# A change to a kernel

A Trainium2 kernel in Tile. Each change is traced through the code before it is run; then its result is given, and at the end why.

## The inputs

From the reference program:

~~~python
D_MODEL = 1024
BATCH = 1
SEQ = 256
DEPTH = 2
HEAD_DIM = 64
GDN_WIDTH = 3 * D_MODEL // 8
CONV_WIDTH = D_MODEL // 4
FOX_WIDTH = D_MODEL - GDN_WIDTH - CONV_WIDTH
MIX_WIDTH = GDN_WIDTH + CONV_WIDTH + FOX_WIDTH
GDN_HEADS = GDN_WIDTH // HEAD_DIM
FOX_HEADS = FOX_WIDTH // HEAD_DIM
GDN_SHORT_CONV = 4
GDN_CHUNK = 64
CONV_KERNEL = 31
FOX_BLOCK = 128
FFN_DENSE = ((8 * D_MODEL // 3 + 127) // 128) * 128
N_EXPERTS = 8
TOP_K = 2
FFN_EXPERT = 7 * D_MODEL // 2
MOE_BLOCK = 128
N_DENSE = (DEPTH + 1) // 2
N_MOE = DEPTH // 2
DEEPNORM_ALPHA = (2 * DEPTH) ** 0.25
DEEPNORM_BETA = (8 * DEPTH) ** -0.25
LN_EPS = 1e-5
NORM_EPS = 1e-6
IN_SIZES = (GDN_WIDTH, GDN_WIDTH, GDN_WIDTH, GDN_HEADS, GDN_HEADS, GDN_WIDTH,
            2 * CONV_WIDTH,
            FOX_WIDTH, FOX_WIDTH, FOX_WIDTH, FOX_HEADS)
IN_COLS = sum(IN_SIZES)
CHUNK = 64
WINDOW = 128
WIN_CHUNKS = WINDOW // CHUNK
BAND = (WIN_CHUNKS + 1) * CHUNK
ATTN_WIDTH = D_MODEL // 2
LRU_WIDTH = D_MODEL
def setup_inputs(seed=0):
    out = dict(first_inputs(seed))
    for name, value in second_inputs(seed + 1).items():
        if name != "x":
            out[name + "_2"] = value
    return out
def setup_inputs(seed=0):
    import zlib
    import numpy as np
    out = dict(_drawn_inputs(seed))
    spreads = {}
    factors = {'gdn_norm_w': 3.478,
     'cnv_dw_b': 3.565,
     'cnv_ln_g': 3.551,
     'cnv_ln_b': 7.442,
     'gate_bias_2': 3.543,
     'attn_sinks_2': 23.894,
     'lru_ba_2': 8.0,
     'lru_bx_2': 4.388,
     'mem_norm_2': 8.0,
     'conv_b_2': 2.873,
     'ffn2_norm_2': 4.315}
    for name, (base, spread) in spreads.items():
        noise = np.random.default_rng([zlib.crc32(name.encode()), seed]).standard_normal(out[name].shape)
        drawn = base * np.exp(spread * noise) if base else spread * noise
        out[name] = jnp.asarray(drawn.astype(out[name].dtype))
    for name, factor in factors.items():
        out[name] = (out[name] * factor).astype(out[name].dtype)
    return out
~~~

## The kernel

This version passes the check below. Parts that the changes do not touch are left out, as marked.

~~~python
import math
from itertools import chain
from contextlib import ExitStack
import numpy as np
import concourse.bass as bass
import concourse.tile as tile
from concourse import mybir
F32 = mybir.dt.float32
F32R = mybir.dt.float32r
BF16 = mybir.dt.bfloat16
I32 = mybir.dt.int32
AF = mybir.ActivationFunctionType
ALU = mybir.AluOpType
AX = mybir.AxisListType
PSUM = bass.MemoryType.PSUM
T = 256
D = 1024
KD = 8
FF = 2816
KF = 22
FE = 3584
NE = 8
ALPHA = 4.0 ** 0.25
CH = 2048
NEG = -1.0e30
LEVELS = (16, 32)
# ... lines 27 to 29 left out
    same = (j // 64) == (c // 64)
# ... lines 31 to 74 left out
C_OFF, C_ARR = _consts()
C_N = C_OFF["mL"][0]
C_F = (C_ARR.shape[1] - C_N) // 128
MASKS = ("mL", "mA", "mC") + tuple(f"M{b}" for b in LEVELS) + tuple(f"M_same{b}" for b in LEVELS + (64,))
def _cols(v):
    return np.ascontiguousarray(np.asarray(v).reshape(-1, 128).T)
# ... lines 81 to 93 left out
        rows[f"sbias{l}"] = np.concatenate([g("gdn_dt_bias")[l], z6, g("fox_f_bias")[l]])
        rows[f"alog{l}"] = np.concatenate([g("gdn_a_log")[l], z6, z6])
        for n in ("ffn1_norm", "mix_norm", "gate_bias", "conv_b", "lru_ba", "lru_bx", "lru_lambda",
                  "mem_norm", "ffn2_norm"):
            cols[f"{n}_2{l}"] = _cols(g(n + "_2")[l])
        cols[f"cw2{l}"] = g("conv_w_2")[l].reshape(4, 8, 128).transpose(2, 1, 0).reshape(128, 32)
        rows[f"sinks{l}"] = g("attn_sinks_2")[l]
    cols["final_norm"] = _cols(g("final_norm_2"))
    rows["sgn"] = np.concatenate([np.ones(6), -np.ones(12)]).astype(np.float32)
    return cols, rows
def _pack(d, axis):
    offs, arrs, o = {}, [], 0
    for k, v in d.items():
        n = v.shape[-1]
        offs[k] = (o, n)
        arrs.append(v)
        o += n
    return offs, np.ascontiguousarray(np.concatenate(arrs, axis))
_SHAPES = {
    'mix_scale': (2, 1024), 'gdn_conv_w': (2, 4, 1152), 'gdn_a_log': (2, 6), 'gdn_dt_bias': (2, 6),
    'gdn_norm_w': (2, 64), 'cnv_dw_w': (2, 31, 256), 'cnv_dw_b': (2, 256), 'cnv_ln_g': (2, 256),
    'cnv_ln_b': (2, 256), 'fox_f_bias': (2, 6), 'ln_mix_g': (2, 1024), 'ln_mix_b': (2, 1024),
    'ln_ffn_g': (2, 1024), 'ln_ffn_b': (2, 1024), 'ffn1_norm_2': (2, 1024), 'mix_norm_2': (2, 1024),
    'gate_bias_2': (2, 3072), 'attn_sinks_2': (2, 8), 'conv_w_2': (2, 4, 1024), 'conv_b_2': (2, 1024),
    'lru_ba_2': (2, 1024), 'lru_bx_2': (2, 1024), 'lru_lambda_2': (2, 1024), 'mem_norm_2': (2, 1024),
    'ffn2_norm_2': (2, 1024), 'final_norm_2': (1024,),
}
_z = {k: np.zeros(s, np.float32) for k, s in _SHAPES.items()}
_c, _r = _params(_z)
P_OFF, _pa = _pack(_c, 1)
R_OFF, _ra = _pack(_r, 0)
P_N, R_N = _pa.shape[1], _ra.shape[0]
SMALL = {
    'x': (128, KD, T), 'mem': (128, KD, T), 'cst': C_ARR.shape, 'pc': (128, P_N), 'pr': (1, R_N),
    'wrt': (128, KD, NE), 'lru': (2, 2, 128, 8, 64),
}
STREAM = {
    's1': 2 * D * 3218 + 2 * D * D + 3 * D * FF,
    'sm': NE * 3 * D * FE,
    's2': 2 * (D * 6400 + 512 * D + D * D + 512 * D + D * D + D * D + 6 * D * FF),
}
RAW = 4
NG2 = 12
CS = 1024
FIRST = 768
NHL = 4
LATE = 1
MORE = 2
AHEAD = 2
FREE = 1
PRE = 4
FILL = dict(s='c'*4,g='c'*7)
WHOLE = 'wwwwwpppwww'
PG = 2
UNITS = {'b1': (), 'b2': ((0,0),), 'b3': (), 'b4': ()}
SETUP = (2, 5)
NU = {'br': 32, 'm': 16, 'w': 18}
PSB = {'mm': 3, 'sm': 2, 'fx': 2, 'st': 1}
QPERM = [0, 4, 1, 5, 2, 6, 3, 7]
class K:
    def __init__(self, tc, nc, a, ctx):
        self.tc, self.nc, self.a, self.ctx = tc, nc, a, ctx
        self.log = {s: [] for s in STREAM}
        self.pos = {s: 0 for s in STREAM}
        self.cur = None
        ep = lambda **kw: ctx.enter_context(tc.tile_pool(**kw))
        self.base = ep(name="base", bufs=1)
        self.wp = ep(name="wp", bufs=1)
        dram = ep(name="dram", bufs=1, space=bass.MemoryType.DRAM)
        self.kv = [dram.tile([128, KD, T], F32, name=f"kv{l}") for l in range(2)]
        self.kvdone, self.later = [[], []], []
        self.pm = ep(name="pm", bufs=1, space=PSUM)
        self.ph = None
        self.more, self.nraw, self.apart, self.early = 0, 0, False, []
        self.lazy, self.nlazy, self.pin, self.free = None, 0, False, 0
    def act(self, out, in_, func, bias=0.0, scale=1.0, **kw):
        if func == AF.Copy:
            return self.nc.scalar.activation(out, in_, func, scale=scale, **kw)
        return self.nc.scalar.activation(out, in_, func, bias=bias, scale=scale, **kw)
    def tt(self, out, a, b, op):
        return self.nc.vector.tensor_tensor(out=out, in0=a, in1=b, op=op)
    def ts(self, out, a, s1, op0, s2=None, op1=None):
        if op1 is None:
            return self.nc.vector.tensor_scalar(out=out, in0=a, scalar1=s1, scalar2=None, op0=op0)
        return self.nc.vector.tensor_scalar(out=out, in0=a, scalar1=s1, scalar2=s2, op0=op0, op1=op1)
    def stt(self, out, a, s, b, op0, op1):
        return self.nc.vector.scalar_tensor_tensor(out=out, in0=a, scalar=s, in1=b, op0=op0, op1=op1)
    def mm(self, out, l, r, start, stop, **kw):
        return self.nc.tensor.matmul(out, lhsT=l, rhs=r, start=start, stop=stop, skip_group_check=True, **kw)
    def mm3(self, out, lp, rp, start, stop):
        (lh, ll), (rh, rl) = lp, rp
        self.mm(out, lh, rh, start, False)
        self.mm(out, lh, rl, False, False)
        self.mm(out, ll, rh, False, stop)
    def tr(self, out, in_):
        n = in_.shape[0]
        return self.nc.tensor.transpose(out, in_, self.c("ident")[:n, :n])
    def split(self, h, l, src, scale=None):
        if scale is None:
            return (self.act(h, src, AF.Copy),
                    self.tt(l, src, h.bitcast(F32), ALU.subtract))
        return (self.act(h, src, AF.Copy, scale=scale),
                self.stt(l, src, scale, h.bitcast(F32), ALU.mult, ALU.subtract))
    def c(self, n):
        o, w = C_OFF[n]
        return self.cst[:, o:o + w]
    def p(self, n, i=None):
        o, w = P_OFF[n]
        return self.pc[:, o:o + w] if i is None else self.pc[:, o + i:o + i + 1]
    def r(self, n):
        o, w = R_OFF[n]
        return self.pr[:, o:o + w]
    def setup(self):
        nc, a = self.nc, self.a
        self.pc = self.base.tile([128, P_N], F32, name="pc")
        self.pr = self.base.tile([128, R_N], F32, name="pr")
        self.cst = self.base.tile([128, C_N], F32, name="cst")
        self.wrt = self.base.tile([128, KD, NE], F32, name="wrt")
        self.ready, self.done, self.once = 0, False, False
    def setup2(self):
# ... lines 214 to 217 left out
        if self.ready == 1:
            ld(out=self.pc, in_=a['pc'])
            self.gch = []
            for l in range(2):
                t = self.base.tile([128, 36], F32, name=f"gch{l}")
# ... lines 223 to 231 left out
        t = self.base.tile([128, len(MASKS), 128], BF16, name="mkb")
        nc.gpsimd.tensor_copy(out=t, in_=f[:, :len(MASKS)])
        self.masks = {n: t[:, i] for i, n in enumerate(MASKS)}
        sel = self.base.tile([128, 512], F32R, name="selt")
        keep(self.act(sel, f[:, len(MASKS):].rearrange("p a b -> p (a b)"), AF.Copy))
        self.selc = sel[:, :18]
        self.selq = sel[:, 128:].rearrange("p (i c) -> p i c", i=3)
    def setup3(self):
# ... lines 240 to 246 left out
        self.identb = self.base.tile([128, 128], BF16, name="identb")
        keep(nc.vector.tensor_copy(out=self.identb, in_=self.c("ident")))
        w = lambda n, m: self.base.tile([128, m], F32, name=n)
# ... lines 250 to 269 left out
    def run_pieces(self, st, pieces, pre=None, whole=False):
        i = 0
        while i < len(pieces):
            n, j = 0, i
            while j < len(pieces) and n + pieces[j][4] <= (FIRST if pre and not i else CH):
                n += pieces[j][4]
                j += 1
# ... lines 277 to 288 left out
            while i < j:
# ... lines 290 to 293 left out
                hi = self.wp.tile([128, CS], F32R, name="hi", tag="hi", bufs=NHL)
                lo = self.wp.tile([128, CS], F32R, name="lo", tag="lo", bufs=NHL)
# ... lines 296 to 307 left out
    def preload(self, st, pieces, m):
        i = 0
        for _ in range(m):
            n, j = 0, i
            while j < len(pieces) and n + pieces[j][4] <= CH:
                n += pieces[j][4]
                j += 1
            self.early.append((pieces[i:j], self.load_chunk(st, pieces[i:j], n)))
            i = j
    def raw(self):
        if self.more and self.apart:
            return self.ph.tile([128, CH], F32, name="raw2", tag="raw2", bufs=self.more)
        if self.more:
            self.nraw += 1
            if self.nraw % (RAW + self.more) == 0 or self.nraw % (RAW + self.more) > RAW:
                return self.ph.tile([128, CH], F32, name="raw2", tag="raw2", bufs=self.more)
        return self.wp.tile([128, CH], F32, name="raw", tag="raw", bufs=RAW)
    def load_chunk(self, st, pieces, n):
        off = self.pos[st]
        self.pos[st] += 128 * n
        self.log[st].append((tuple(pieces), off, n))
        raw = self.raw()
        src = self.a[st][off:off + 128 * n].rearrange("(p n) -> p n", p=128)
        self.nc.sync.dma_start(out=raw[:, :n], in_=src)
        return raw
    def bank(self, tag="mm", shape=(2, 256), dt=F32):
        return self.pm.tile([128] + list(shape), dt, name="ps_" + tag, tag=tag, bufs=PSB[tag])
    def sb(self, shape, name, dt=F32, bufs=1):
        return self.ph.tile([128] + list(shape), dt, name=name, tag=name, bufs=bufs)
    def projS(self, *args, **kw):
        for _ in self.projG(*args, **kw):
            pass
    def projG(self, st, groups, K_, rhs, evict, korder=None, hook=None, pre=None, pin=False, whole=None):
# ... lines 341 to 344 left out
        self.pin, self.free = self.lazy is not None, FREE
        for g in groups:
            banks = [self.bank('mm' if j < PSB['mm'] else 'fx') for j in range((len(g) + 1) // 2)]
            for n, k in enumerate(order):
                for j in range(len(g)):
                    if pin:
                        self.pin, self.free = m % (CS // 128) == 0, 0
# ... lines 352 to 355 left out
                    if whole is not None:
                        self.mm(banks[j // 2][:, j % 2], lp, whole[:, k], (n == 0 and (j % 2 == 0)), (n == K_ - 1))
                        if m % 4 == 0 and (n, j) != (K_ - 1, len(g) - 1):
                            yield
                        continue
                    if j == 0:
                        rp = rhs(k)
                    self.mm3(banks[j // 2][:, j % 2], lp, rp, start=(n == 0 and (j % 2 == 0)), stop=(n == K_ - 1))
                    if m % (CS // 128) == 0 and (n, j) != (K_ - 1, len(g) - 1):
                        yield
            if not pin:
                self.pin, self.lazy = False, None
            self.mem_evict()
            if hook:
                hook()
            for j in range(0, len(g), 2):
                n = min(2, len(g) - j)
                evict(i0 + j, n, banks[j // 2][:, :n])
            i0 += len(g)
            yield
    def pieces(self, groups, order):
        return [(n, ix, k * 128, c0, 128) for g in groups for k in order for (n, ix, c0) in g]
    def projM(self, *args, **kw):
        for _ in self.projMG(*args, **kw):
            pass
# ... lines 381 to 403 left out
    def stats(self, n, mean, late_=LATE, st=None):
        st = self.bank("st", shape=(2, 2)) if st is None else st
        keep = {}
        def mms(c, src, start, stop):
            for t in range(2):
                self.mm(st[:, t, c:c + 1], src[:, t * 128:t * 128 + 128], self.c("one"), start=start and t == 0, stop=stop)
        def add(c, z):
            late, last = c >= max(1, n - late_), c == n - 1
            whole = last and not late
            if mean:
# ... lines 414 to 419 left out
                else:
                    acc = keep.get('za')
                    if acc is None:
                        acc = keep['za'] = self.base.tile([128, T], F32, name="sz", tag="sz", bufs=1)
# ... lines 424 to 427 left out
            if c == 0:
                keep['q'] = self.base.tile([128, T], F32, name="sq", tag="sq", bufs=1)
# ... lines 430 to 442 left out
    def rstd(self, var, name, o=None):
        if o is None:
            o = self.small([2], name + "_r")
        self.nc.gpsimd.tensor_tensor(out=o, in0=var, in1=self.c("mhalf"), op=ALU.pow)
        return o
    def small(self, shape, name, dt=F32, bufs=2):
        return self.base.tile([128] + list(shape), dt, name=name, tag=name, bufs=bufs)
    def ln_finish(self, st, n, eps):
        m = self.small([2, 2], "ln_m")
        self.ts(m, st[:, :2, :2], 1.0 / n, ALU.mult)
        v = self.small([2], "ln_v")
        self.tt(v, m[:, :, 0], m[:, :, 0], ALU.mult)
        self.tt(v, m[:, :, 1], v, ALU.subtract)
        self.ts(v, v, 0.0, ALU.max, eps, ALU.add)
        r = self.rstd(v, "ln")
        mr = self.small([2], "ln_mr")
        self.stt(mr, m[:, :, 0], -1.0, r, ALU.mult, ALU.mult)
        b = self.bank("sm")
        for i, col in enumerate((r, mr)):
            for t in range(2):
                self.mm(b[:, i, t * 128:t * 128 + 128], col[:, t:t + 1].to_broadcast([128, 128]), self.c("ident"),
                        start=(i == 0 and t == 0), stop=True)
        return b
    def rms_finish(self, st, n=D, out=None):
        v = self.small([2], "rms_v")
        self.ts(v, st[:, :2, 1], 1.0 / n, ALU.mult, 1e-6, ALU.add)
        r = self.rstd(v, "rms", out and out[1])
        b = self.bank("sm", shape=(T,))
        for t in range(2):
            self.mm(b[:, t * 128:t * 128 + 128], r[:, t:t + 1].to_broadcast([128, 128]), self.c("ident"),
                    start=(t == 0), stop=True)
        R = out[0] if out else self.small([T], "R", bufs=2)
        self.act(R, b, AF.Copy)
        return R, r
    def new_x(self, name):
        return self.base.tile([128, KD, T], F32, name=name, tag="xz", bufs=2)
    def new_hl(self):
        h = self.base.tile([128, KD, T], F32R, name="xh", tag="xh", bufs=1)
        l = self.base.tile([128, KD, T], F32R, name="xl", tag="xl", bufs=1)
        return h, l
    def tmp(self, name="tmp", shape=(T,), dt=F32):
        return self.base.tile([128] + list(shape), dt, name=name, tag="tmp", bufs=8)
    def xhl(self, k):
        while self.lazy and self.nlazy < min(KD, k + AHEAD):
            self.lazy(self.nlazy)
            self.nlazy += 1
        return self.xh[:, k], self.xl[:, k]
    def phase(self):
        return self.tc.tile_pool(name="phase", bufs=1)
    def ffn(self, st, n1, n3, n2, idx, evict, rms=None, mid=None, mid2=None):
        box = {}
        h = self.ph.tile([128, KF, T], F32R, name="ffh", tag="ffh", bufs=1)
        l = self.ph.tile([128, KF, T], F32R, name="ffl", tag="ffl", bufs=1)
        def ev(i, n, ps):
            f = i // 2
            R = box.get('R')
            if R is not None:
                ab = self.sb([2, T], "ffab", bufs=3)
                self.tt(ab, ps, R[:, None, :].to_broadcast([128, 2, T]), ALU.mult)
            else:
                ab = ps
            s = self.tmp("ffs")
            self.act(s, ab[:, 0], AF.Silu)
            self.tt(s, s, ab[:, 1], ALU.mult)
            self.split(h[:, f], l[:, f], s)
        def rhs(k):
            pair = self.xhl(k)
            if rms and k == KD - 1 and not box:
                box['R'] = rms()
            return pair
# ... lines 513 to 523 left out
    def up_groups(self, n1, n3, idx):
        g0 = PSB['mm'] + PSB['fx']
        fs = [list(range(g0))] + [[f] for f in range(g0, KF)]
        return [[(n, idx, f * 128) for f in g for n in (n1, n3)] for g in fs]
    def resid_ln(self):
        z = self.new_x("z")
        st, add = self.stats(KD, True)
        x = self.x
        def ev(c0, n, ps):
            for i in range(n):
                c = c0 + i
                self.stt(z[:, c], x[:, c], ALPHA, ps[:, i], ALU.mult, ALU.add)
                add(c, z[:, c])
        return z, st, ev
    def ln_apply(self, z, b, gname, bname, hl=True, gain=None):
        x = self.new_x("x")
        h, l = self.new_hl() if hl else (None, None)
        st, add = self.stats(KD, False) if gain else (None, None)
        def chunk(c):
            t1 = self.tmp()
            self.tt(t1, z[:, c], b[:, 0], ALU.mult)
            self.tt(t1, t1, b[:, 1], ALU.add)
            self.act(x[:, c], t1, AF.Identity, bias=self.p(bname, c), scale=self.p(gname, c))
            if hl:
                self.split(h[:, c], l[:, c], x[:, c], self.p(gain, c) if gain else None)
            if gain:
                add(c, x[:, c])
        self.lazy, self.nlazy = chunk, 0
        self.x, self.xh, self.xl = x, h, l
        return st
    def ffn_block1(self, l):
        with self.phase() as self.ph:
            z, st, ev = self.resid_ln()
            self.ffn('s1', 'ffn_w1', 'ffn_w3', 'ffn_w2', l, ev, mid=self.mem_stats,
                     mid2=(lambda: self.mem_load('b2')) if UNITS['b2'] else None)
            b = self.ln_finish(st, D, 1e-5)
            self.ln_apply(z, b, f"ln_ffn_g{l}", f"ln_ffn_b{l}")
            self.mem_units('b2')
    def resid_rms(self, scale, gain):
        z = self.new_x("z")
# ... lines 564 to 566 left out
        def ev(c0, n, ps):
            for i in range(n):
                c = c0 + i
                self.stt(z[:, c], ps[:, i], scale, x[:, c], ALU.mult, ALU.add)
                add(c, z[:, c])
                if gain:
                    self.split(h[:, c], l[:, c], z[:, c], self.p(gain, c))
        return z, st, h, l, ev
    def softmax_T(self, segs, sink=None, scale=1.0):
        ns = len(segs)
        m = self.small([2], "fmx", bufs=4)
        sm = self.small([2], "fsum", bufs=4)
        pp = self.ph.tile([128, 2, T], F32, name="fp", tag="fp", bufs=2)
# ... lines 580 to 599 left out
        sT = self.ph.tile([128, 4, 128], F32, name="fpT", tag="fpT", bufs=3)
# ... lines 601 to 606 left out
    def mixer1(self, l, first=False):
        with self.phase() as self.ph:
            self._mixer1(l, first)
    def _mixer1(self, l, first):
        nc = self.nc
        x = self.x
        W = 'w_in'
# ... lines 614 to 620 left out
        G = self.sb([5, T], "G")
# ... lines 622 to 644 left out
            def rhs(k):
                if k in SETUP:
                    self.setup2()
                return self.xhl(k)
        def start():
            self.projS('s1', [kq], KD, rhs, ev_qkv(0), pre=pre)
        a1 = self.small([2, 18], "a1", bufs=1)
        bc = lambda r: r[:, None, :].to_broadcast([128, 2, 18])
        def ev_v(t, ps):
            self.act(fv[:, t], ps[:, :384], AF.Copy)
            self.tt(a1[:, t], ps[:, 384:402], self.r(f"sbias{l}"), ALU.add)
# ... lines 656 to 668 left out
        def evict(i0, n, ps):
            if i0 < 3:
                ev_qkv(6)(i0, n, ps)
            else:
                ev_rest(i0 - 3, n, ps)
# ... lines 674 to 676 left out
        def parts():
            yield from self.projMG('s1', 'w_in_v', l, 0, 402, KD, pair, ev_v, "fx", whole=x if WHOLE[0] == 'w' else None)
            i0 = 0
            for i, gr in enumerate(cl):
                yield from self.projG('s1', [gr], KD, pair, lambda j, n, ps, i0=i0: evict(i0 + j, n, ps),
                                      whole=x if WHOLE[1 + i] == 'w' else None)
                i0 += len(gr)
        stream = parts()
        conv = self.conv_taps(l, uu)
        def fill(p):
            for n in p:
                if n == 'c':
                    next(stream, None)
                else:
                    for _ in range(int(n)):
                        next(conv, None)
# ... lines 693 to 736 left out
        groups = [[('w_out', l, c * 128) for c in range(0, 6)]] + [[('w_out', l, c * 128)] for c in range(6, 8)]
        at = 'b1' if l == 0 else 'b3'
        self.mem_load(at)
        self.projS('s1', groups, KD, lambda k: (mh[:, k], ml[:, k]), ev, korder=order)
        if l == 1:
            self.routed = self.route(z, *st)
            self.mem_units(at)
            return
        b = self.ln_finish(st, D, 1e-5)
        self.ln_apply(z, b, f"ln_mix_g{l}", f"ln_mix_b{l}")
        self.mem_units(at)
    def g1(self, name):
        return self.ph.tile([128, 3, 128], F32, name=name, tag="g1", bufs=6)
    def g2(self, name, shape=(3, T)):
        return self.ph.tile([128] + list(shape), F32, name=name, tag="g2", bufs=NG2)
    def rows_r(self, src, ps_rows):
        n = src.shape[2]
        rx = self.ph.tile([128, 2, 128], F32, name="rx", tag="rx", bufs=1)
        self.nc.gpsimd.memset(rx, 0.0)
        hi = rx[:, :, 0:n]
        hr = self.small([2, 12], "rxh", F32R, bufs=1)
        self.act(hr[:, :, :n], src, AF.Copy)
        self.nc.vector.tensor_copy(out=hi, in_=hr[:, :, :n].bitcast(F32))
        self.tt(rx[:, :, 32:32 + n], src, hi, ALU.subtract)
        for t in range(2):
            self.tr(ps_rows[:, t], rx[:, t])
    def gdn_squares(self, qkv):
        ss = self.bank("sm", shape=(2, 12))
        for i in range(6):
            sq = self.tmp("zq")
            self.act(sq, qkv[i // 3][:, i % 3], AF.Square)
            for t in range(2):
                self.mm(ss[:, t, 2 * i:2 * i + 2], sq[:, t * 128:t * 128 + 128], self.c("hsel"),
                        start=(i == 0 and t == 0), stop=True)
        return ss
    def gdn(self, l, qkv, lr, g, lnb, fill):
        nc = self.nc
        q, k, v = qkv
        H = lambda i, par: 2 * i + par
# ... lines 776 to 791 left out
        rows = self.ph.tile([128, T], F32R, name="rows", tag="rows", bufs=1)
# ... lines 793 to 807 left out
        def gram(dec, other):
            for t in range(2):
                s = slice(t * 128, t * 128 + 128)
                for par in range(2):
                    hp = slice(par * 64, par * 64 + 64)
                    pg = self.bank("sm", shape=(3, 128))
                    for i in range(3):
                        self.mm(pg[:, i], k[hp, i, s], other[hp, i, s], start=True, stop=True)
                    self.tt(dec[t][:, par], pg, dec[t][:, par], ALU.mult)
            return dec
        L = gram(decay(0, "mL", rL), k)
# ... lines 819 to 841 left out
        dl = self.ph.tile([128, 12, 16], F32, name="dl", tag="dl", bufs=1)
# ... lines 843 to 847 left out
        xt = self.ph.tile([128, 12, 16], F32, name="xt16", tag="xt16", bufs=1)
        nc.vector.tensor_copy(out=xt, in_=d16)
        prod = self.ph.tile([128, 12 * 16], F32, name="xpr", tag="xpr", bufs=1)
        for i0 in range(0, 16, 2):
            dd = self.ph.tile([128, 2, 192], F32, name="dd", tag="dd", bufs=2)
# ... lines 853 to 864 left out
        X = [self.g2("X", (6, 128)) for _ in range(2)]
        XT = [self.g2("XT", (6, 128)) for _ in range(2)]
        def expand(t, n, b):
            r = 128 // b
            self.tt(XT[t].rearrange("p m (r j) -> p m r j", r=r), n[:, :, None, :].to_broadcast([128, 6, r, b]),
                    self.masks[f"M_same{b}"].rearrange("p (r j) -> p r j", r=r)[:, None].to_broadcast([128, 6, r, b]),
                    ALU.mult)
        for b in LEVELS:
            for t in range(2):
                A = At[t]
# ... lines 875 to 891 left out
                n = self.ph.tile([128, 6, 2 * b], F32, name="xc", tag=f"xc{b}", bufs=2)
# ... lines 893 to 931 left out
        S = [None]
# ... lines 933 to 992 left out
    def conv_taps(self, l, uu):
        acc = self.cv = self.ph.tile([128, 2, T], F32, name="cvacc", tag="cv", bufs=1)
        w = lambda i, j: self.cdw[l][:, i * 31 + j:i * 31 + j + 1]
        for i in range(2):
            self.ts(acc[:, i], uu[:, i], w(i, 30), ALU.mult, self.p(f"cnv_dw_b{l}", i), ALU.add)
        yield
        for s in range(1, 31):
            for i in range(2):
                self.stt(acc[:, i, s:], uu[:, i, :T - s], w(i, 30 - s), acc[:, i, s:], ALU.mult, ALU.add)
            yield
    def conv_norm(self, l, G):
        acc = self.cv
        st, add = self.stats(2, True)
        for i in range(2):
            add(i, acc[:, i])
        b = self.ln_finish(st, 256, 1e-5)
        for i in range(2):
            t1 = self.tmp()
            self.tt(t1, acc[:, i], b[:, 0], ALU.mult)
            self.tt(t1, t1, b[:, 1], ALU.add)
            self.act(G[:, 3 + i], t1, AF.Identity, bias=self.p(f"cnv_ln_b{l}", i), scale=self.p(f"cnv_ln_g{l}", i))
    def fox(self, l, fq, fk, fv, logf, mh, ml):
# ... lines 1015 to 1022 left out
        cr = self.ph.tile([128, T], F32R, name="cr", tag="cr", bufs=1)
        self.act(cr, pr.rearrange("p t c -> p (t c)"), AF.Copy)
        for i in range(3):
            PT = []
# ... lines 1027 to 1049 left out
    def moe(self, l):
        with self.phase() as self.ph:
            self.more, self.nraw = MORE, 0
            st = self._moe(l)
            self.more = 0
            return st
    def router_weights(self, l):
        sm = lambda sh, n: self.small(sh, n, bufs=1)
# ... lines 1058 to 1069 left out
        self.trib = self.base.tile([128, 2, 128], BF16, name="trib")
# ... lines 1071 to 1076 left out
    def resid_moe(self):
# ... lines 1078 to 1082 left out
        def add(c):
# ... lines 1084 to 1091 left out
            if c == 0:
                keep['q'] = self.base.tile([128, T], F32, name="sq", tag="sq", bufs=1)
# ... lines 1094 to 1103 left out
        def ev(c0, n, ps):
            for c in range(c0, c0 + n):
                self.stt(z[:, c], x[:, c], ALPHA, ps[:, c - c0], ALU.mult, ALU.add)
                add(c)
# ... lines 1108 to 1156 left out
            mx = self.small([2], "gmx")
            nc.vector.tensor_reduce(out=mx, in_=lg, axis=AX.X, op=ALU.max)
            bc = lambda w: w[:, :, None].to_broadcast([128, 2, NE])
            gate = self.small([2, NE], "gatee")
            self.tt(gate, lg, bc(mx), ALU.subtract)
            self.act(gate, gate, AF.Exp)
            self.tt(gate, gate, sel, ALU.mult)
            gs = self.small([2], "gsum")
            nc.vector.tensor_reduce(out=gs, in_=gate, axis=AX.X, op=ALU.add)
            nc.vector.reciprocal(gs, gs)
            self.tt(gate, gate, bc(gs), ALU.mult)
            cnt = self.small([1], "cnt")
            nc.vector.tensor_reduce(out=cnt, in_=rp[:, 2], axis=AX.X, op=ALU.max)
            cnti = self.small([1], "cnti", I32)
            nc.vector.tensor_copy(out=cnti, in_=cnt)
            return gate, cnti
        def rest2():
            b = self.bank("st")
            for i, col in enumerate((r, mr)):
                for t in range(2):
                    self.mm(b[:, i, t * 128:t * 128 + 128], col[:, t:t + 1].to_broadcast([128, 128]), self.c("ident"),
                            start=(i == 0 and t == 0), stop=True)
            acc = self.new_x("acc")
            for c in range(KD):
                self.tt(acc[:, c], z[:, c], b[:, 0], ALU.mult)
                self.tt(acc[:, c], acc[:, c], b[:, 1], ALU.add)
            return acc
        def rest3(acc):
            for c in range(KD):
                self.act(acc[:, c], acc[:, c], AF.Identity, bias=self.ag[:, 1, c:c + 1], scale=self.ag[:, 0, c:c + 1])
        tok = lambda w: w.rearrange("p t c b a -> p t (c b) a")
        return tok(xth), tok(xtl), rank, rest, rest2, rest3
    def _moe(self, l):
        nc = self.nc
        xth, xtl, rank, rest, rest2, rest3 = self.routed
        box = {}
        def gates():
            box['gate'], box['cnti'] = rest()
            return box['gate']
        def sums(n):
            if n == 0:
                box['acc'] = rest2()
            else:
                rest3(box['acc'])
            return box['acc']
        box['st'] = self.bank("st", shape=(2, 2))
        p0 = self.pos['sm']
        def stats():
            return self.stats(KD, True, 0, box['st'])[1]
        self._experts(l, xth, xtl, rank, gates, sums, 0, stats())
        gate, acc, cnti = box['gate'], box['acc'], box['cnti']
        self.pos['sm'] = p0
        keep = self.log['sm']
        self.log['sm'] = []
        self.mem_load('b4')
        for u in UNITS['b4']:
            self.preload('s2', self.mem_pieces(*u), 1)
        self.preload('s2', self.pieces(self.up_groups(*[f"ffn1_w_{n}_2" for n in ("gate", "up")], 0), range(KD)),
                     PRE - len(UNITS['b4']) - len(set(l_ for l_, _ in UNITS['b4'])))
        rv = nc.values_load(cnti[0:1, 0:1], min_val=0, max_val=T,
                            skip_runtime_bounds_check_because="a count of at most 256 tokens")
        early, self.early, self.apart = self.early, [], True
        with self.tc.If(rv > 128):
            self._experts(l, xth, xtl, rank, lambda: gate, lambda n: acc, 1, stats())
        assert self.log['sm'] == keep
        self.early, self.apart = early, False
        st = box['st']
        b = self.ln_finish(st, D, 1e-5)
        st = self.ln_apply(acc, b, f"ln_ffn_g{l}", f"ln_ffn_b{l}", gain="ffn1_norm_20")
        self.mem_units('b4')
        return st
    def _experts(self, l, xth, xtl, rank, gates, sums, tile_, add):
        nc = self.nc
        NB = FE // 512
        if tile_:
            rk = self.small([2, NE], "rank2")
            self.ts(rk, rank, -128.0 * tile_, ALU.add)
            rank = rk
        xg, st = {}, {}
        def prep(e0):
            oh = self.ph.tile([128, 2, 2, 128], F32R, name="oh", tag="oh", bufs=2)
            for t in range(2):
                for e in range(2):
                    self.ts(oh[:, t, e], self.c("iota"), rank[:, t, e0 + e:e0 + e + 1], ALU.is_equal)
            h = self.ph.tile([128, KD, 2, 128], F32R, name="xgh", tag="xgh", bufs=2)
            lo = self.ph.tile([128, KD, 2, 128], F32R, name="xgl", tag="xgl", bufs=2)
            for c in range(KD):
                ps = self.bank("sm", shape=(2, 128))
                n = 0
                for t in range(2):
                    for src in (xth, xtl):
                        self.mm(ps, src[:, t, c], oh[:, t], start=(n == 0), stop=(n == 3))
                        n += 1
                x32 = self.ph.tile([128, 2, 128], F32, name="xg32", tag="xg32", bufs=2)
                g, b = self.p(f"ln_mix_g{l}", c), self.p(f"ln_mix_b{l}", c)
                if e0 or c % 2:
                    self.act(x32, ps, AF.Identity, bias=b, scale=g)
                    self.act(h[:, c], x32, AF.Copy)
                else:
                    self.ts(x32, ps, g, ALU.mult, b, ALU.add)
                    self.act(h[:, c], ps, AF.Identity, bias=b, scale=g)
                self.tt(lo[:, c], x32, h[:, c].bitcast(F32), ALU.subtract)
            if e0 == 0:
                st['gate'] = gates()
            gate = st['gate']
            oht = self.ph.tile([128, 2, 2, 128], F32R, name="oht", tag="oht", bufs=2)
            for e in range(2):
                ps = self.bank("sm", shape=(2, 128))
                for t in range(2):
                    self.tr(ps[:, t], oh[:, t, e].bitcast(F32))
                self.act(oht[:, e], ps, AF.Copy)
            gp = self.bank("sm", shape=(2,))
            for e in range(2):
                for t in range(2):
                    self.mm(gp[:, e:e + 1], oh[:, t, e].bitcast(F32), gate[:, t, e0 + e:e0 + e + 1],
                            start=(e == 0 and t == 0), stop=(t == 1))
            gs = self.small([2], "gslot")
            self.act(gs, gp, AF.Copy)
            for e in range(2):
                xg[e0 + e] = (h[:, :, e], lo[:, :, e], oht[:, e], gs[:, e:e + 1])
        def up(e, fb):
            h, lo = xg[e][:2]
            ps = {}
            for n in ('moe_w1', 'moe_w3'):
# ... lines 1281 to 1285 left out
            s = self.ph.tile([128, 4, 128], F32, name="es", tag="es", bufs=2)
# ... lines 1287 to 1290 left out
        def down(e, fb, s):
# ... lines 1292 to 1294 left out
            hh = self.ph.tile([128, 4, 128], F32R, name="hh", tag="hh", bufs=2)
            hl = self.ph.tile([128, 4, 128], F32R, name="hl", tag="hl", bufs=2)
            self.split(hh, hl, pt)
            if fb == 0:
                st['y'] = [self.pm.tile([128, 512], F32, name=f"py{i}", tag="fx", bufs=PSB["fx"]) for i in range(2)]
            end = fb == NB - 1
            last = end and e == NE - 1
            def part(i, w, j):
                self.mm3(st['y'][i], (hh[:, j], hl[:, j]), w, start=(fb == 0 and j == 0), stop=(end and j == 3))
# ... lines 1304 to 1317 left out
        def finish(e, i):
            oht, gs = xg[e][2:]
            yh = self.ph.tile([128, 4, 128], F32R, name="yh", tag="yh", bufs=2)
            yl = self.ph.tile([128, 4, 128], F32R, name="yl", tag="yl", bufs=2)
            self.split(yh, yl, st['y'][i].rearrange("p (a b) -> p a b", a=4), gs)
            for c in range(0, 4, 2):
                ps = self.bank("sm")
                for a in range(2):
                    for n, src in enumerate((yh, yl)):
                        self.mm(ps[:, a], src[:, c + a], oht.rearrange("p t s -> p (t s)"), start=(n == 0 and a == 0),
                                stop=(n == 1))
                c0 = 4 * i + c
                self.tt(acc[:, c0:c0 + 2], acc[:, c0:c0 + 2], ps, ALU.add)
                if e == NE - 1:
                    for a in range(2):
                        add(c0 + a, acc[:, c0 + a])
        prep(0)
        acc = sums(0)
        pend = None
        for e in range(NE):
            for fb in range(NB):
                s = up(e, fb)
                if e == 0 and fb == 3:
                    sums(1)
                if pend is not None:
                    down(*pend)
                pend = (e, fb, s)
                if e % 2 == 1 and fb == 2 and e + 1 < NE:
                    prep(e + 1)
        down(*pend)
    def u(self, tag, name, dt=F32, shape=(T,)):
        return self.ph.tile([128] + list(shape), dt, name=name, tag=tag, bufs=NU[tag])
    def ffn_block2(self, n, l, st, gain):
        with self.phase() as self.ph:
            z, st2, h, lo, ev = None, None, None, None, None
            box = {}
            def evict(c0, n_, ps):
                if not box:
                    box['r'] = self.resid_rms(0.5, gain)
                box['r'][4](c0, n_, ps)
            self.ffn('s2', f"{n}_w_gate_2", f"{n}_w_up_2", f"{n}_w_down_2", l, evict, lambda: self.rms_finish(st)[0])
            z, st2, h, lo, _ = box['r']
            self.x, self.xh, self.xl = z, h, lo
            return st2
    def mem_stats(self):
        mt = self.raw().rearrange("p (k t) -> p k t", k=KD)
        self.nc.sync.dma_start(out=mt, in_=self.a['mem'])
        st, add = self.stats(KD, False)
        for c in range(KD):
            add(c, mt[:, c])
        self.mem = self.rms_finish(st, out=(self.small([T], "memR", bufs=1), self.small([2], "memr", bufs=1)))
    def mem_pieces(self, l, u):
        W = 'w_mem_kv_2'
        h = u % 2
        if u < 2:
            return [(W, l, k * 128, (2 * h + j) * 128, 128) for k in range(KD) for j in range(2)]
        return [(W, l, k * 128, 512 + h * T, T) for k in range(KD)]
    def mem_load(self, at):
        self.mts = {}
        for l in sorted(set(l for l, _ in UNITS[at])):
            mt = self.raw().rearrange("p (k t) -> p k t", k=KD)
            self.nc.sync.dma_start(out=mt, in_=self.a['mem'])
            for k in range(KD):
                self.act(mt[:, k], mt[:, k], AF.Copy, scale=self.p(f"mem_norm_2{l}", k))
            self.mts[l] = mt
    def mem_units(self, at):
        for l, u in UNITS[at]:
            mt = self.mts[l]
            ps = self.bank("mm" if at == "b3" else "sm")
            h = u % 2
            n = 0
            for (_, _, r, c, w), wt in self.run_pieces('s2', self.mem_pieces(l, u), whole=True):
                k = r // 128
                if u < 2:
                    self.mm(ps[:, n % 2], wt, mt[:, k], n == 0, k == KD - 1)
                else:
                    for t in range(2):
                        self.mm(ps[:, t], mt[:, k, t * 128:t * 128 + 128], wt, n == 0 and t == 0, k == KD - 1)
                n += 1
            self.kvdone[l].append(u)
            self.later.append((l, u, ps))
        if at == "b3":
            self.mem_evict()
    def mem_evict(self):
        keep = self.tc.keep_in_program_order
        for l, u, ps in self.later:
            for j in range(2):
                t = self.tmp("kvt")
                keep(self.act(t, ps[:, j], AF.Copy))
                keep(self.nc.scalar.dma_start(out=self.kv[l][:, 2 * (u % 2) + j if u < 2 else 4 + 2 * j + u % 2], in_=t))
        self.later = []
    def mem_kv(self, l):
        R, r = self.mem
        done = self.kvdone[l]
        km = [self.u("w", "km") for _ in range(4)]
        vm = [[self.u("w", "vm") for _ in range(2)] for _ in range(2)]
        W = 'w_mem_kv_2'
        if done:
            kv = self.raw().rearrange("p (k t) -> p k t", k=KD)
            for u in done:
                for j in range(2):
                    i = 2 * (u % 2) + j if u < 2 else 4 + 2 * j + u % 2
                    self.nc.sync.dma_start(out=kv[:, i], in_=self.kv[l][:, i])
                    if u < 2:
                        self.tt(km[i], kv[:, i], R, ALU.mult)
                    else:
                        self.act(vm[j][u % 2], kv[:, i], AF.Copy, scale=r[:, j:j + 1])
        if len(done) == 4:
            return km, vm
        mt = self.raw().rearrange("p (k t) -> p k t", k=KD)
        self.nc.sync.dma_start(out=mt, in_=self.a['mem'])
        mh = [self.u("m", "mmh", F32R) for _ in range(KD)]
        ml = [self.u("m", "mml", F32R) for _ in range(KD)]
        got = set()
        def pr(k):
            if k not in got:
                got.add(k)
                for inst in self.split(mh[k], ml[k], mt[:, k], self.p(f"mem_norm_2{l}", k)):
                    self.tc.keep_in_program_order(inst)
            return mh[k], ml[k]
        heads = [i for i in range(4) if i // 2 not in done]
        def ev_k(i0, n, ps):
            for j in range(n):
                self.tt(km[heads[i0 + j]], ps[:, j], R, ALU.mult)
# ... lines 1442 to 1444 left out
        def ev_v(t, ps):
            for n, i in enumerate(halves):
                self.act(vm[t][i], ps[:, n * T:n * T + T], AF.Copy, scale=r[:, t:t + 1])
        if halves:
            self.projM('s2', W, l, 512 + halves[0] * T, T * len(halves), KD, pr, ev_v)
        return km, vm
    def mixer2(self, l, st):
        with self.phase() as self.ph:
            return self._mixer2(l, st)
    def _mixer2(self, l, st):
        nc = self.nc
        W = 'w_in_2'
# ... lines 1457 to 1462 left out
        def lru_in(i0, n, ps):
            for j in range(n):
                self.tt(gi[i0 + j], ps[:, j], R, ALU.mult)
# ... lines 1466 to 1489 left out
        def ev_y(i0, n, ps):
            for j in range(n):
                self.tt(yr[i0 + j], ps[:, j], R, ALU.mult)
# ... lines 1493 to 1498 left out
        def ev_q(i0, n, ps):
            for j in range(n):
                i = i0 + j
                if i < 4:
                    self.stt(qs[i], ps[:, j], 0.125, R, ALU.mult, ALU.mult)
                else:
                    self.tt(kT, ps[:, j], R, ALU.mult)
# ... lines 1506 to 1511 left out
        for i in range(4):
            PT = []
            for kv in range(2):
# ... lines 1515 to 1518 left out
                ss = self.ph.tile([128, 384], F32, name="ss", tag="ss", bufs=2)
# ... lines 1520 to 1545 left out
        def ev_c(i0, n, ps):
            for j in range(n):
                self.tt(cq[i0 + j], ps[:, j], R, ALU.mult)
# ... lines 1549 to 1552 left out
        for i in range(4):
# ... lines 1554 to 1556 left out
            PT = self.softmax_T([(ps[:, t], T) for t in range(2)], scale=128.0 ** -0.5)
# ... lines 1558 to 1564 left out
        def ev_g(c):
            def ev(i, n, ps):
                gg = self.u("w", "gg")
                self.tt(gg, ps[:, 0], R, ALU.mult)
                self.act(gg, gg, AF.Tanh, scale=0.5, bias=self.hb["gate_bias"][l][:, i * KD + c:i * KD + c + 1])
                gates[c, i] = gg
            return ev
# ... lines 1572 to 1574 left out
        def merge(c):
            br = (('w_attn_out_2', 4, oh, ol), ('w_mem_out_2', 4, mh, ml), ('w_lru_out_2', 8, lh, ll))
            first = None
            for b, (n, K_, h_, l_) in zip((0, 2, 1), br):
                g = gates[c, b]
                def ev(i, n_, ps):
                    self.stt(g, g, 1.0, ps[:, 0], ALU.add, ALU.mult)
                self.projS('s2', [[(n, l, c * 128)]], K_, lambda k: (h_[k], l_[k]), ev)
                if first is None:
                    first = g
# ... lines 1585 to 1587 left out
        NG = 5
# ... lines 1589 to 1599 left out
    def load_x(self, ap):
        x = self.x = self.new_x("x")
        self.nc.sync.dma_start(out=x[:, :2], in_=ap[:, :2])
    def load_rest(self):
        self.nc.sync.dma_start(out=self.x[:, 2:], in_=self.a['x'][:, 2:])
    def split_x(self, gain=None):
        self.xh, self.xl = self.new_hl()
        for c in range(KD):
            self.split(self.xh[:, c], self.xl[:, c], self.x[:, c], self.p(gain, c) if gain else None)
    def x_stats(self):
        st, add = self.stats(KD, False)
        for c in range(KD):
            add(c, self.x[:, c])
        return st
    def final(self, st, out):
        R, _ = self.rms_finish(st)
        y = self.new_x("y")
        for c in range(KD):
            self.stt(y[:, c], self.x[:, c], self.p("final_norm", c), R, ALU.mult, ALU.mult)
            self.nc.sync.dma_start(out=out[:, c], in_=y[:, c])
# ... lines 1620 to 1633 left out
    def run(self, out):
        self.load_x(self.a['x'])
        self.setup()
        self.mixer1(0, True)
        self.ffn_block1(0)
        self.mixer1(1)
        st = self.moe(1)
        for l in range(2):
            st = self.ffn_block2('ffn1', l, st, f"mix_norm_2{l}")
            st = self.mixer2(l, st)
            st = self.ffn_block2('ffn2', l, st, "ffn1_norm_21" if l == 0 else None)
        self.final(st, out)
# ... lines 1646 to 1661 left out
def _stream(inp, log, size):
    out = np.empty((size,), np.float32)
    cache = {}
    for pieces, off, n in log:
        dst = out[off:off + 128 * n].reshape(128, n)
        o = 0
        for name, idx, row, col, w in pieces:
            if (name, idx) not in cache:
                cache[name, idx] = _weight(inp, name, idx)
            dst[:, o:o + w] = cache[name, idx][row:row + 128, col:col + w]
            o += w
    return out
def _smalls(inp):
    g = lambda n: np.asarray(inp[n])
    tl = lambda m: np.ascontiguousarray(m.T.reshape(KD, 128, T).transpose(1, 0, 2))
    cols, rows = _params(inp)
    lru = np.stack([g('lru_wa_2'), g('lru_wx_2')], 1)
    return {
        'x': tl(g('x')[0]), 'mem': tl(g('mem_2')[0]), 'cst': C_ARR, 'pc': _pack(cols, 1)[1],
        'pr': _pack(rows, 0)[1][None, :],
        'wrt': np.ascontiguousarray(g('moe_router')[0].reshape(KD, 128, NE).transpose(1, 0, 2)),
        'lru': np.ascontiguousarray(lru.reshape(2, 2, 8, 2, 64, 64).transpose(0, 1, 3, 4, 2, 5)).reshape(2, 2, 128, 8, 64),
    }
def _build(nc, tc_cls, main):
    a = {}
    for n, s in SMALL.items():
        a[n] = nc.dram_tensor("in_" + n, list(s), F32, kind="ExternalInput").ap()
    for n, s in STREAM.items():
        a[n] = nc.dram_tensor("in_" + n, [s], F32, kind="ExternalInput").ap()
    out = nc.dram_tensor("out_0", [128, KD, T], F32, kind="ExternalOutput").ap()
    with tc_cls(nc) as tc:
        with ExitStack() as ctx:
            k = K(tc, nc, a, ctx)
            main(k, out)
    return k
def kernel(**inputs):
    import concourse.bacc as _bacc
    import concourse.tile as _tile
    from concourse.bass_utils import run_bass_kernel_spmd as _run
    nc = _bacc.Bacc("TRN2", target_bir_lowering=False, num_devices=1)
    k = _build(nc, _tile.TileContext, lambda k, out: k.run(out))
    arrays = {"in_" + n: v for n, v in _smalls(inputs).items()}
    for n, s in STREAM.items():
        arrays["in_" + n] = _stream(inputs, k.log[n], s)
    r = _run(nc, [arrays], core_ids=[0])
    y = r.results[0]["out_0"]
    return np.ascontiguousarray(y.transpose(2, 1, 0).reshape(T, D))[None]
~~~

## The check

Each version is built for the chip and then run in the instruction-level simulator with its race detector on. The run must end, and the outputs must be finite and agree with the reference within bounds. A version can fail by a data race, a semaphore race, a deadlock, NaN or inf, wrong values, a read of memory that it has not written, or a refusal by the build. The simulator fills memory that was never written with NaN and refuses most reads of bytes that still belong to an earlier tile. Tile gives a tile its slot at its first write; tiles of one tag take their slots in the order in which the code first writes them, while other ready work may be reordered; a deadlock over slots is found when the kernel is built.

## Change 1, to the kernel above

~~~diff
--- before.py
+++ after.py
@@ -145,7 +145,7 @@
 FILL = dict(s='c'*4,g='c'*7)
 WHOLE = 'wwwwwpppwww'
 PG = 2
-UNITS = {'b1': (), 'b2': ((0,0),), 'b3': (), 'b4': ()}
+UNITS = {'b1': (), 'b2': (), 'b3': ((0, 0), (0, 1)), 'b4': ((0,2),), 'b5': ()}
 SETUP = (2, 5)
 NU = {'br': 32, 'm': 16, 'w': 18}
 PSB = {'mm': 3, 'sm': 2, 'fx': 2, 'st': 1}
@@ -1208,11 +1208,12 @@
         self.pos['sm'] = p0
         keep = self.log['sm']
         self.log['sm'] = []
-        self.mem_load('b4')
-        for u in UNITS['b4']:
+        self.mem_load('b4', 'b5')
+        for u in UNITS['b4'] + UNITS['b5']:
             self.preload('s2', self.mem_pieces(*u), 1)
         self.preload('s2', self.pieces(self.up_groups(*[f"ffn1_w_{n}_2" for n in ("gate", "up")], 0), range(KD)),
-                     PRE - len(UNITS['b4']) - len(set(l_ for l_, _ in UNITS['b4'])))
+                     PRE - len(UNITS['b4'] + UNITS['b5']) - len(self.mts))
+        self.mem_units('b4')
         rv = nc.values_load(cnti[0:1, 0:1], min_val=0, max_val=T,
                             skip_runtime_bounds_check_because="a count of at most 256 tokens")
         early, self.early, self.apart = self.early, [], True
@@ -1223,7 +1224,7 @@
         st = box['st']
         b = self.ln_finish(st, D, 1e-5)
         st = self.ln_apply(acc, b, f"ln_ffn_g{l}", f"ln_ffn_b{l}", gain="ffn1_norm_20")
-        self.mem_units('b4')
+        self.mem_units('b5')
         return st
     def _experts(self, l, xth, xtl, rank, gates, sums, tile_, add):
         nc = self.nc
@@ -1372,9 +1373,9 @@
         if u < 2:
             return [(W, l, k * 128, (2 * h + j) * 128, 128) for k in range(KD) for j in range(2)]
         return [(W, l, k * 128, 512 + h * T, T) for k in range(KD)]
-    def mem_load(self, at):
+    def mem_load(self, *at):
         self.mts = {}
-        for l in sorted(set(l for l, _ in UNITS[at])):
+        for l in sorted(set(l for a in at for l, _ in UNITS[a])):
             mt = self.raw().rearrange("p (k t) -> p k t", k=KD)
             self.nc.sync.dma_start(out=mt, in_=self.a['mem'])
             for k in range(KD):
~~~

### Trace

1. The hunks, in order.
   - `UNITS`: `b2` loses (0,0). `b3` gains (0,0) and (0,1), `b4` gains (0,2), and `b5` is a new empty key. Touched: `raw` slots, PSUM tags `mm` and `sm`, the `s2` stream order, `kvdone`.
   - `_moe`, before the `If`: `mem_load('b4', 'b5')`, preloads over both keys, count `PRE - 1 - len(self.mts)`, and `mem_units('b4')` ahead of `values_load`.
   - `_moe`, after the `If`: `mem_units('b5')` replaces `mem_units('b4')`.
   - `mem_load(*at)`: takes the union of layers over several keys.

2. Keys and arguments. `ffn_block1(0)` passes `mid2=None` because `UNITS['b2']` is empty, and its `mem_units('b2')` loops over nothing. `mixer1(0)` calls `mem_load('b1')`, so `at=('b1',)` and `mts={}`. `mixer1(1)` uses `b3`: layers {0}, one `mt`. No caller passes a key that is missing from `UNITS`.

3. `raw` slots at `b3`. Here `self.more` is 0, so `raw()` returns tag `raw` of `wp`, 4 slots. `mt` takes one while `w_out` streams through the other three. Unit (0,0) has 16 pieces of 128 columns, 2048 in all: one chunk. Unit (0,1) is also one chunk. At most `mt` and two unit chunks are live beside draining `w_out` chunks, whose readers come earlier in the code. The slots suffice.

4. Data at `b3`. The DMA fills all 8x256 columns of `mt`, then ACT scales each `mt[:, k]` in place by `mem_norm_20`. The first matmul of a unit has `start` at n=0; n=1 writes the other half of the bank without it. The Trainium skill's PSUM page says a start clears the bits of the whole bank and quadrants, so n=1 overwrites and later k add. The last trip is k=7 with stop. Operands are fp32 SBUF and the output is one bank. The sums are right.

5. Do the two `b3` units deadlock on PSUM? `bank("mm")` has 3 slots, and both units hold one until `if at == "b3": self.mem_evict()`. The w_out banks are read by `ev` before `route`. What `route` may keep in `mm` until `rest()` is left out. The printed lines show no such hold, and `mem_units` itself chooses `mm` precisely at `b3`. This stays a residual risk.

6. Eviction at `b3`. Four `kvt` tiles of tag `tmp` (8 slots) are written by ACT and sent to `kv[0][:, i]`. For u=0, i is 0 and 1; for u=1, i is 2 and 3. These are disjoint slices of a Tile DRAM tile, so later reads get their dependency. `later` is emptied.

7. `raw` in `_moe`. Each (e, fb) trip reads w1 and w3 (4096 columns each) and the down weights (4096), which is 6 chunks of 2048; 8·7·6 = 336, matching 336·128·2048 = NE·3·D·FE. The chunk calls inside are partly left out, but the total agrees with the constant. The next four calls are 337 to 340, residues 1 to 4 modulo 6, so all land in tag `raw`. They are `mt`, the unit chunk, and 4-1-1 = 2 up chunks. The earlier version also made four calls. None is a `raw2` tile that would outlive the phase.

8. The `early` list. It holds [unit chunk, up chunk 0, up chunk 1]. `mem_units('b4')` asks `run_pieces` for `mem_pieces(0,2)`, the very piece list of the first entry (8 pieces of 256, 2048 columns). The lines of `run_pieces` that take from `early` are left out; that a preload is consumed first-in first-out is what `preload` exists for. The remaining two are saved as `early`, the list is emptied for the `If`, and they are restored afterwards for `ffn_block2`. `log['sm']` is untouched by `s2` loads, so `assert self.log['sm'] == keep` sees the same list.

9. Unit (0,2) matmuls. For u=2, `mt[:, k, t*128:...]` is the stationary operand and `wt` of 256 columns moves. Start occurs only at n=0, t=0; t=1 finds clear bits and overwrites. `ps` is one `sm` bank of (2,256) fp32, 2048 bytes. Legal and complete.

10. Does holding that `sm` bank across the `If` deadlock? No `mem_evict` runs for `b4` until the first `projG` of `ffn_block2`, so one of two `sm` slots is occupied through the whole conditional. Inside, `prep` uses an `sm` tile per c, read by ACT or DVE in the same trip; then one per `oht`, then `gp`, each read at once. `finish` reads its `ps` by a DVE add before the next. Each is finished without a second live `sm` tile. The transpose bank of `down` is left out; the printed `self.split(hh, hl, pt)` consumes it straight away, so even an `sm` choice is serial. One slot is enough, only slower.

11. After the `If`, `ln_finish` takes the second `sm` slot for `b`, which lives until lazy chunk 7. In `ffn`, `rms()` asks for a further `sm` bank at k=7. `xhl(7)` runs before it: `nlazy < min(8, 9)` drives every chunk, so all reads of `b` precede the request, and they depend on `acc`, `b` and parameters only. That slot frees. The unit's bank is then read by `self.mem_evict()` after the group. No cycle is formed.

12. Could a second expert tile disturb `ps` or `mt`? `mt` and the unit chunk are last read by matmuls placed before the `If`; `ps` keeps its own bank, unlike the `sm` bank the block reuses. `box['st']` already crosses the conditional as a PSUM tile. No shared bank arises.

13. `mem_kv(0)` now sees `done=[0,1,2]`. The reload reads i=0,1,2,3 and, for u=2, i=4 and 6; all were written in steps 6 and 11 (4+2j). `km[0..3]` and `vm[j][0]` are filled. `heads` is empty, since i//2 is 0 or 1. How the key projection handles an empty list is left out (1442 to 1444). `halves` should be [1]; `projM` then reads columns 768 to 1023 and `ev_v` fills `vm[t][1]` from `ps[:, 0:256]`. Each value tile has one writer.

14. Stream totals. Units moved ahead in `s2` are skipped later, so the size is unchanged, and `_stream` follows the log in issue order. This agrees with the buffer size provided the empty-head case loads nothing.

15. Weighing. No printed line gives a failure. The riskiest new access is the `sm` bank held over the `If` and into `ffn_block2`; it closes through serial `sm` use inside and through `xhl(7)` releasing `b` before `rms()`. Remaining doubts are hidden `mm` holds in `route` and the empty head list. The forecast is a pass.

Verdict before the run: it passes the check (chance of passing: 77 in 100).

### Result

The version deadlocked.

~~~text
DeadlockException: Deadlock detected!
Tile ps_sm_15032 (needed by I-15022, BassTileConditionalBlock from kernel.py::1220) is waiting for a slot of tag 'sm' of pool 'pm' (bufs=2); only 1 of that tag's slots is held (by ps_sm_14998), but this control-flow block can't start until as many are free as its body uses.
Tile raw_24220 (needed by I-24221, InstDMACopy from kernel.py::331) is waiting for a slot of tag 'raw' (without tag= or offset=, a tile's tag is its name) of pool 'wp' (bufs=4); all of that tag's slots are held by raw_14994, raw_14996, raw_24074, raw_24141.
If the tiles on a line above must be live at the same time, raise bufs= for their tag or give some of them another tag.
  line 1703, in kernel: k = _build(nc, _tile.TileContext, lambda k, out: k.run(out))
  line 1693, in _build: with tc_cls(nc) as tc:
~~~

## Trying a fix

The message says that the block at line 1220, `with self.tc.If(rv > 128)`, starts only when as many `sm` slots are free as its body uses. `PSB['sm']` is 2 and one is held by `ps_sm_14998`. That is the bank of unit (0,2): the added `self.mem_units('b4')` takes it before the `If`, while its reader, `mem_evict`, comes only in `ffn_block2`, behind the block. Step 10 counted live tiles, not this entry condition. The `raw` line likely follows: `raw_14994` and `raw_14996` look like the two preloaded up chunks, whose readers also stand behind the block. A repair must read the unit's bank before the `If`. `mem_units` already does so for `b3`, so its condition is the place; `b5` runs after the block.

~~~diff
--- before.py
+++ after.py
@@ -1398,5 +1398,5 @@
             self.kvdone[l].append(u)
             self.later.append((l, u, ps))
-        if at == "b3":
+        if at in ("b3", "b4"):
             self.mem_evict()
     def mem_evict(self):
~~~

The two `kvt` copies now stand before the `If` and need only the unit's matmuls, so the `sm` bank is released and both slots can be free at entry. The new load is two `tmp` tiles of eight, freed by their stores, which depend on nothing in the block. The later `mem_evict` finds an empty list. Left-out lines on `early` and on an empty `heads` list remain a risk for order and values, but tracing had finished; a pass is likely. Chance of passing: 83 in 100.

The patched version passed the check.

The pass confirms that reading the unit's bank before the `If` clears the deadlock; the patched version was not run on a chip. The patch cures the fault for the check and keeps unit (0,2) ahead of the block. It gives up running the two `kvt` copies beside the matmuls of `ffn_block2`. A plain `self.mem_evict()` after `self.mem_units('b4')` in `_moe` would be another place, untested. The "must" of the try is too strict: with unit (0,2) under `b5`, its bank would be taken only after the block. The reading of the `raw` line stays likely.

## Why change 1 failed

The rule comes from the message: a Tile `If` starts only when a tag has as many free slots as its body uses, not counting a slot already held by a tile that is handed in to the body, like `box['st']`. Tile may reorder ready work, but the late eviction could not plausibly move ahead: its `self.tmp("kvt")` shares tag `tmp` with the `t1` tiles that `ln_apply` writes earlier, and those read `acc`, which the body updates. Before the change `b4` was empty and its `mem_units` call stood after the block.

On a chip. The build stops while the instructions are being ordered, so no program exists and nothing reaches a chip.

The trace in hindsight. Step 10 failed. It asked exactly whether the held `sm` bank deadlocks across the `If`, then closed with "One slot is enough, only slower". It assumed that the body's tiles are granted one by one, as in straight-line code. The printed code gave the count: `'sm': 2`, `self.bank("sm", ...)` calls in `prep` and `finish`, and a held `ps` whose reader is the later `mem_evict`.

Step 12's precedent does not carry over: `box['st']` crosses the block too, but `stats(KD, True, 0, box['st'])` hands that tile in, so no new `st` tile is asked for there.

Step 11 placed the eviction correctly after the group but looked for a cycle only with `rms`, not with the block. Step 15 repeats the error of step 10 where it says that the held bank "closes through serial `sm` use inside". The doubts in step 15, `mm` holds at `b3` and an empty head list, stand unchanged in the patched version, which passed, so neither was the fault.

To carry over. When a change keeps a tile held across a Tile `If` because a reader of it comes after the block, count the slots of its tag that can be free when the block starts against as many as the body uses, since serial use inside the body does not make fewer enough.
